# A change to a kernel

A Trainium2 kernel in raw Bass. Each change is traced through the code before it is run; then its result is given, and at the end why.

## The inputs

From the reference program:

~~~python
D_MODEL = 1024
BATCH = 1
SEQ = 1024
DEPTH = 1
DEC_BATCH = 8
DEC_SEQ = 4
PAST_LEN = 512
PAGE_SIZE = 128
SSM_WIDTH = D_MODEL // 2
SSM_GROUP = 16
N_SSM_GROUPS = SSM_WIDTH // SSM_GROUP
SSM_STATE = 64
N_HEADS = 8
HEAD_DIM = 64
ATTN_WIDTH = N_HEADS * HEAD_DIM
N_IDX_HEADS = 8
IDX_DIM = 64
TOPK_MAX = 256
Q_BLOCK = 128
N_BUCKETS = 32
MAX_DISTANCE = 128
D_FF = 4 * D_MODEL
EPS = 1e-6
IN_SPLITS = (SSM_WIDTH, ATTN_WIDTH, ATTN_WIDTH, ATTN_WIDTH, N_IDX_HEADS * IDX_DIM, IDX_DIM, N_IDX_HEADS, D_MODEL, D_MODEL)
D_IN = SSM_WIDTH + 3 * ATTN_WIDTH + N_IDX_HEADS * IDX_DIM + IDX_DIM + N_IDX_HEADS + 2 * D_MODEL
kernel_name = 'hybrid_s5_dsa_gated_decode_step'
~~~

## The kernel

This version passes the check below. Parts that the changes do not touch are left out, as marked.

~~~python
import math
from contextlib import ExitStack
import numpy as np
import concourse.bass as bass
from concourse import mybir
P = 128
D = 1024
KD = D // P
SEQ = 1024
NB, NS = 8, 4
T = SEQ + NB * NS
NT = SEQ // P + 1
H, HD = 8, 64
AW = H * HD
# ... lines 15 to 29 left out
TH = T // 3
# ... lines 31 to 50 left out
def own(i):
    return slice(0, P) if i < NT - 1 else slice(P - NB * NS, P)
# ... lines 53 to 66 left out
def hybrid_kernel(nc, a, outs):
# ... lines 68 to 70 left out
    def sem(name):
        return nc.alloc_semaphore(name=name)
# ... lines 73 to 89 left out
    def view_r(name, off, *dims):
        n = int(np.prod(dims))
        x = nc.alloc_sbuf_tensor_at(name, [P, n], F32R, offset=ARENA_AT + 4 * off)
        return shaped(x[:, :], dims)
    def f32(x):
        return x.bitcast(F32)
    def split_mm(out, lhs, rhs, start, stop, more=False):
        nc.tensor.matmul(out, lhs[0], rhs[0], start=start, stop=False, skip_group_check=more)
        nc.tensor.matmul(out, lhs[0], rhs[1], start=False, stop=False, skip_group_check=more)
        return nc.tensor.matmul(out, lhs[1], rhs[0], start=False, stop=stop, skip_group_check=more)
    def scratch(name, shape):
        return nc.dram_tensor(name, shape, F32, kind="Internal").ap()
    u_dram = scratch("u_dram", [AW, L, UC])
# ... lines 103 to 124 left out
    hT = (view_r("h_hi", 2200, KD, T), view_r("h_lo", 10648, KD, T))
    WC = 256
    w_raw = [view(19096 + 4096 * q, KD, WC) for q in range(2)]
    w_low = [view_r(f"w_lo{q}", 19096 + 4096 * q, KD, WC) for q in range(2)]
    w_high = [view_r(f"w_hi{q}", 21144 + 4096 * q, KD, WC) for q in range(2)]
# ... lines 130 to 245 left out
    with nc.Block() as block:
# ... lines 247 to 253 left out
        root_done = sem("s1_root")
# ... lines 255 to 399 left out
        def _(pool):
# ... lines 401 to 412 left out
            for n in range(2 * NT):
                i, k4 = divmod(n, 2)
                at_ = (slice(None), slice(4 * k4, 4 * k4 + 4), slice(i * P, i * P + tw(i)))
# ... lines 416 to 424 left out
        def _(act):
# ... lines 426 to 430 left out
            def root(i):
                act.wait_ge(mean_done, i + 1)
                n = tw(i)
                nc.scalar.activation(rstd[0:n, i:i + 1], rstd[0:n, i:i + 1], ACT.Sqrt).then_inc(root_done, 1)
# ... lines 435 to 439 left out
            def u_out(k):
# ... lines 441 to 446 left out
                if part == 2:
                    smp = bank[:, cn * L:TH].rearrange("p (b t) -> p t b", t=NS)
# ... lines 449 to 499 left out
            for n in range(3):
                act.wait_ge(mm_done, n + 1)
                cols = slice(TH * n, TH * (n + 1))
                bank = psum[:, (4 + n) % 6, 0:TH]
# ... lines 504 to 514 left out
            for n in range(12):
                m, t3 = divmod(n, 3)
# ... lines 517 to 520 left out
                nc.scalar.activation(qiT[:, m, TH * t3:TH * (t3 + 1)], psum[:, (7 + n) % 6, 0:TH], ACT.Copy).then_inc(ev_done, 1)
# ... lines 522 to 575 left out
        def _(dve):
# ... lines 577 to 587 left out
            def scale(i):
                n = tw(i)
                dve.wait_ge(root_done, i + 1)
# ... lines 591 to 744 left out
            for z in range(2):
                q = slice(32 * z, 32 * z + GI)
# ... lines 747 to 750 left out
            def select_weights():
                dve.wait_ge(wcol_in, 16 * BG * H)
                for g in range(NG):
                    for b in range(BG):
                        rb = slice(HR * b, HR * (b + 1))
# ... lines 756 to 777 left out
        def _(pe):
            mm, tr = nc.tensor.matmul, nc.tensor.transpose
# ... lines 780 to 790 left out
            def project_u(n):
# ... lines 792 to 798 left out
                for k in range(KD):
                    last = split_mm(psum[:, 2 + n % 4, 0:TH], w_parts(m // 2, k, P * (m % 2), P * (m % 2 + 1)),
                                    h_parts(k, TH * part, TH * (part + 1)), k == 0, k == KD - 1)
# ... lines 802 to 823 left out
            def bias_rows(h):
                if h >= 2:
                    pe.wait_ge(bias_ev, h - 1)
                mm(psum[:, 6 + h % 2, 0:3 * P], relbb[0:NBUCK, h, :], onehot[0:NBUCK, :],
# ... lines 828 to 830 left out
            def project(n):
                c = 2 if n < 3 else 3 + (n - 3) // 6
                m, t3 = (0, n) if n < 3 else ((n - 3) // 3 % 2, (n - 3) % 3)
# ... lines 834 to 837 left out
                for k in range(KD):
                    last = split_mm(psum[:, (4 + n) % 6, 0:TH], w_parts(c, k, P * m, P * (m + 1)),
                                    h_parts(k, TH * t3, TH * (t3 + 1)), k == 0, k == KD - 1)
# ... lines 841 to 868 left out
            for n in range(0, G // 4, 2):
                if n >= 4:
                    pe.wait_ge(kern_ev, n - 2)
                for q in range(4):
                    for r in range(2):
                        for z in range(2):
                            half = slice(64 * z, 64 * z + 64)
                            last = mm(psum[0:GI, (n + z) % 4, q * P:(q + 1) * P], Bb[half, r, 4 * (n // 2) + q, :],
# ... lines 877 to 879 left out
            def project_v(n, k):
                if n >= 1 and k == 0:
                    pe.wait_ge(v_out, n)
                last = split_mm(psum[:, 6, 0:WC], h_parts(k, tok0(n), tok0(n) + P), w_parts(5, k, 0, WC),
# ... lines 884 to 893 left out
            def prompt_units(p):
# ... lines 895 to 899 left out
                for n0 in range(0, nk_, 512):
                    n1 = min(nk_, n0 + 512)
                    for odd in range(2):
                        half = slice(64 * odd, 64 * odd + 64)
                        last = mm(psum[:, 2 * ((u + odd) % 3) + n0 // 512, 0:n1 - n0], qiT[half, h // 2, i * P:(i + 1) * P],
# ... lines 905 to 915 left out
            def sample_units():
# ... lines 917 to 919 left out
                for g in range(NG):
                    half = slice(HD * g, HD * (g + 1))
                    place = 2 * ((2 * SAMPLE + g) % 3)
                    for s_ in range(BG):
                        mm(psum[HR * s_:HR * (s_ + 1), place, :], qiS[half, BG * g + s_].rearrange("p h t -> p (h t)"),
                           kbT[s_][half, :], start=True, stop=True, tile_position=(HD * g, HR * s_))
                    for s_ in range(BG):
                        at_ = SEQ + NS * (BG * g + s_)
                        last = mm(psum[HR * s_:HR * (s_ + 1), place + 1, 0:NS],
                                  qiS[half, BG * g + s_].rearrange("p h t -> p (h t)"), kiT[half, at_:at_ + NS],
                                  start=True, stop=True, tile_position=(HD * g, HR * s_))
                    last.then_inc(unit_mm, 1)
            def sample_sums():
                pe.wait_ge(sel_done, NB)
                pe.wait_ge(relu_done, 2 * SAMPLE + 2)
                for g in range(NG):
                    for n0, n1 in ((0, PAST), (PAST, LS)):
                        last = mm(psum[0:NB * NS, SUMS + n0 // PAST, 0:n1 - n0], wsel[:, g, :], Rb[g][:, n0:n1],
                                  start=(g == 0), stop=(g == NG - 1))
                last.then_inc(sacc_done, 1)
            for pair in range(PAIRS):
                if pair == SAMPLE:
                    sample_units()
                else:
                    prompt_units(2 * pair if pair < SAMPLE else 2 * pair - 2)
                if pair == PAIRS - 1:
                    sample_sums()
                for n, k in V_OF_PAIR[pair]:
                    project_v(n, k)
                if pair in PAGE_OF_PAIR:
                    pages_T(PAGE_OF_PAIR[pair])
    nc.clear_and_free_semaphores([
        *x_in, par_loaded, g1_in, ident_done, zeroed, sq_done, mean_done, root_done, x_scaled,
        xT_done, sc_done, h_hi_done, h_lo_done, par_T, c_T, c_ev, dt_done, act_par, par_ready, u_mm, u_ev, u_st,
        tabs, kern_mm, kern_ev, kern_st, bt_T, *bt_ev, relb_done, bias_mm, bias_ev, *bias_st, dve_chain,
        pt_in, *pg_in, wi_st, v_mm, v_out, *v_st,
        wcol_in, ki_st, mm_done, ev_done, kw_T, kw_ev, wsc_done, qiS_done, unit_mm, relu_done, acc_done, pT_done, pT_ev,
        sacc_done, sel_done])
    nc.all_engine_barrier()
    st_in = view(45304 + WC, 2, P)
    Uy = view(36568, G, YC)
    M = view(40952, G, P)
    turn = view(36568, 2, GP, NC)
    turn_t = [view(o, GP * (NC // 2)) for o in (40664, 41688)]
# ... lines 964 to 969 stand in the diff
    gst = view(45048, 2, TH)
    y2 = view(32344, 4, T)
    so = view(31640, 4 * P)
    Yt = view(45860, 4, L, YC)
    Tb = view(36856, H, 2 * P)
    qT = view(39832, 4, T)
    kT = view(44056, 4, T)
    ys_raw = view(2200, 4, T)
    ysG = (view_r("ys_hi", 6424, 4, T), view_r("ys_lo", 2200, 4, T))
    masks = view(50600, 2 * (SC_WORDS // 4)).bitcast(BF16)
    WIDE = NT - 3
    wide_masks = view(50600 + sc_off[WIDE] // 2, (keys_of(WIDE) + keys_of(WIDE + 1)) // 2)
    NTK = NT - FIRST
    bits = [small(NTK) for _ in range(2)]
    keep_b, thr_b = (x.bitcast(I32) for x in bits)
    thr_f = bits[1]
    cnt = small(NTK)
    kvec = small(NTK)
    need = small(NTK)
    allow = small(NTK)
    allow2 = small(NTK)
    nudge = small(NTK)
    ONE_ULP = 2.0 ** -24 * (1 + 2.0 ** -12)
    ACT_TILES = (3, 6, 7)
    ALONE = 3
    H4 = WC // HD
    msq = small(2, H4)
    tb_in = sem("tb_in")
    def mask_of(i):
        return masks[0:tw(i), sc_off[i]:sc_off[i] + keys_of(i)]
    def counting(i):
        return all_scores[0:tw(i), 0:keys_of(i)] if i >= WIDE else wide_masks[0:tw(i), 0:keys_of(i)]
    def rounds_by_v(n):
        return ALONE + max(0, (n - 1) // 2)
    def rounds_by_gate(j):
        if j < 6:
            return ALONE + 4 + (2 * j) // 3
        if j < 27:
            return SCAN_AT + (j - 6) // 2
        return min(32, SCAN_AT + 10 + (4 * (j - 27)) // 5)
    def skew(h, rows_, cols):
# ... lines 1011 to 1017 stand in the diff
    V0 = [n if n < VA else I0 + 1 + n - VA for n in range(NT)]
    G0 = I0 + 1 + NT - VA
    Y0 = G0 + len(GJ)
    Q0 = Y0 + len(VSETS)
    L0 = Q0 + len(QJ)
    BANKS = 6
    SCAN_AT = 11
    def k_stores(n, slot):
        return len([m for m in range(2 * NT, n) if m % 3 == slot])
    with nc.Block() as block:
        mm_done = sem("s3_mm")
        out_done = sem("s3_out")
        m_zero = sem("s3_m_zero")
        m_in = sem("s3_m_in")
        uy_in = sem("s3_uy_in")
        st_loaded = sem("s3_st_loaded")
        pool_chain = sem("s3_pool_chain")
        turned = sem("s3_turned")
        scanned = sem("s3_scanned")
        v_st = [sem("s3_v_st0"), sem("s3_v_st1")]
        g_st = [sem("s3_g_st0"), sem("s3_g_st1")]
        ys_st = [sem("s3_ys_st0"), sem("s3_ys_st1")]
        yt_in = [sem(f"s3_yt_in{m}") for m in range(4)]
        gelu_done = sem("s3_gelu")
        state_T = sem("s3_state_T")
        so_done = sem("s3_so")
        so_st = sem("s3_so_st")
        masked = sem("s3_masked")
        thr_done = sem("s3_thr")
        act_counted = sem("s3_act_counted")
        dve_chain = sem("s3_dve_chain")
        sq_done = sem("s3_sq")
        mean_done = sem("s3_mean")
        root_done = sem("s3_root")
        bank_free = sem("s3_bank_free")
        nrm_done = sem("s3_nrm")
        T_done = sem("s3_T")
# ... lines 1055 to 1060 stand in the diff
        def _(sp):
            for n in range(NT):
                sp.wait_ge(out_done, V0[n] + 1)
                sp.dma_start(rows(nv, n)[:, WC:2 * WC], vst[own(n), n % 2, :]).then_inc(v_st[n % 2], 16)
                if n == VA - 1:
                    sp.wait_ge(v_st[1], 16)
                    for r, name in enumerate(("state_ssm_re", "state_ssm_im")):
                        sp.dma_start(st_in[:, r, :], a[name].rearrange("l b (g h) s -> (l b g) (h s)", h=2)).then_inc(st_loaded, 16)
            load_w(sp, 8)
            for n, (c, m, t3) in enumerate(GJ):
                if n % 6 == 5:
                    sp.wait_ge(mm_done, G0 + n + 1)
                    load_w(sp, 9 + c)
                sp.wait_ge(out_done, G0 + n + 1)
                sp.dma_start(gate_dram[2 * c + m, :, TH * t3:TH * (t3 + 1)], gst[:, n % 2, :]).then_inc(g_st[n % 2], 16)
                t = n - len(GJ) + L + 5
                if t == 0:
                    sp.wait_ge(m_zero, 1)
                if 0 <= t < L:
                    b = L - 1 - t
                    sp.dma_start(M[GI * b:GI * (b + 1), :, GI * t:P],
                                 kern_dram[:, :, 0:P - GI * t]).then_inc(m_in, 16)
                    sp.dma_start(Uy[GI * t:GI * (t + 1), :, :],
                                 u_dram.rearrange("(g i) t c -> t i g c", i=GI)[L - 1 - t][:, :, 0:YC]).then_inc(uy_in, 16)
            for z in range(2):
                gs = slice(G // 2 * z, G // 2 * (z + 1))
                sp.wait_ge(out_done, Y0 + (6, len(VSETS))[z])
                for t in range(L):
                    sp.dma_start(ys_dram.rearrange("g o t c -> t o g c")[t][:, gs],
                                 Uy[GI * t:GI * (t + 1), gs, :]).then_inc(ys_st[z], 16)
            sp.wait_ge(so_done, 1)
            for r in range(2):
                sp.dma_start((sre_p, sim_p)[r].rearrange("l b (g h) s -> (l b g) (h s)", h=2),
# ... lines 1094 to 1104 left out
            sp.dma_start(wglu, a["w_glu"].rearrange("l (k p) e -> p (l k) e", p=P)).then_inc(wglu_in, 16)
            for n, (which, c, i) in enumerate(QJ):
# ... lines 1107 to 1109 left out
                if which:
                    sp.wait_ge(nrm_done, n + 1)
                    sp.dma_start(rows(nk, i)[:, WC * c:WC * (c + 1)], nrm[own(i), n % 3, :]).then_inc(k_st[n % 3], 16)
# ... lines 1113 to 1116 left out
            for q in range(3):
                sp.wait_ge(k_st[q], 16 * k_stores(len(QJ), q))
        @block.gpsimd
        def _(pool):
            tt = nc.gpsimd.tensor_tensor
# ... lines 1122 to 1128 left out
            pool.wait_ge(out_done, I0 + 1)
            start = [S[:, r, :, NC + 1:NC + 1 + NB] for r in range(2)]
            late = [S[:, r, :, NC + 2 + NB:SC] for r in range(2)]
            a4 = [aps4[:, r, :].unsqueeze(2).broadcast_to([P, GP, NB]) for r in range(2)]
            t1, t2 = (x[:, 0:GP * NB].rearrange("p (g b) -> p g b", b=NB) for x in turn_t)
            for r, (x, y, op) in enumerate(((start[0], start[1], ALU.subtract), (start[1], start[0], ALU.add))):
                link(tt(t1, a4[0], x, ALU.mult))
                link(tt(t2, a4[1], y, ALU.mult))
                link(tt(t1, t1, t2, op))
                link(tt(ends[:, r].rearrange("p b g -> p g b"), t1, late[r], ALU.add))
            link(pool.memset(turn[:, 0, :, 0:1], 1.0))
            link(pool.memset(turn[:, 1, :, 0:1], 0.0))
            for k in range(7):
                if k == 6:
                    split_low(pool, 8)
                lo = 1 << k
                n = lo - 1
                link(pool.tensor_copy(turn[:, :, :, lo], phase[:, :, k, :]))
                if not n:
                    continue
                er, ei = (phase[:, r, k, :].unsqueeze(2).broadcast_to([P, GP, n]) for r in range(2))
                fr, fi = (turn[:, r, :, 1:lo] for r in range(2))
                t1, t2 = (x[:, 0:GP * n].rearrange("p (g c) -> p g c", c=n) for x in turn_t)
                link(tt(t1, fr, er, ALU.mult))
                link(tt(t2, fi, ei, ALU.mult))
                link(tt(turn[:, 0, :, lo + 1:2 * lo], t1, t2, ALU.subtract))
                link(tt(t1, fr, ei, ALU.mult))
                link(tt(t2, fi, er, ALU.mult))
                link(tt(turn[:, 1, :, lo + 1:2 * lo], t1, t2, ALU.add))
            pool.memset(mark, 0.0).then_inc(turned, 1)
            for n in range(9, 13):
                split_low(pool, n)
            pool.wait_ge(scanned, 1)
# ... lines 1162 to 1167 stand in the diff
            def count_until(r_end):
                while counted[0] < r_end:
                    act.wait_ge(thr_done, counted[0] + 1)
                    for i in ACT_TILES:
                        j = i - FIRST
                        nc.scalar.activation(mask_of(i), scores(i), ACT.Sign, bias=thr_f[:, j:j + 1], scale=-1.0,
                                             accum_out=cnt[:, j:j + 1]).then_inc(act_counted, 1)
                    counted[0] += 1
            def take_v(n):
                act.wait_ge(mm_done, V0[n] + 1)
                if n >= 2:
                    act.wait_ge(v_st[n % 2], 16 * (n // 2))
                nc.scalar.activation(vst[own(n), n % 2, :], psum[own(n), V0[n] % BANKS, 0:WC], ACT.Copy).then_inc(out_done, 1)
            split_high(act, 7)
            for n in range(VA):
                take_v(n)
            for n, (half, g0, cnt_) in enumerate(VSETS):
                act.wait_ge(mm_done, S0 + n + 1)
                for r in range(2):
                    ins = nc.scalar.activation(S[64 * half:64 * half + 64, r, g0:g0 + cnt_, 1:SC],
                                               psum[64 * r:64 * r + 64, (S0 + n) % BANKS, 0:cnt_ * UC]
                                               .rearrange("p (g c) -> p g c", c=UC), ACT.Copy)
                ins.then_inc(out_done, 1)
            act.wait_ge(mm_done, I0 + 1)
            act.wait_ge(out_done, I0)
            for r in range(2):
                ins = nc.scalar.activation(S[:, r, :, NC + 1:NC + 1 + NB].rearrange("p g b -> p b g"),
                                           psum[:, I0 % BANKS, r * P:(r + 1) * P].rearrange("p (b g) -> p b g", g=GP), ACT.Copy)
            ins.then_inc(out_done, 1)
            for n in range(VA, NT):
                count_until(rounds_by_v(n))
                take_v(n)
            for b in range(2):
                act.wait_ge(v_st[b], 16 * len(range(b, NT, 2)))
            split_high(act, 8)
            for j, (c, m, t3) in enumerate(GJ):
                n = G0 + j
                count_until(rounds_by_gate(j))
                act.wait_ge(mm_done, n + 1)
                if j >= 2:
                    act.wait_ge(g_st[j % 2], 16 * (j // 2))
                nc.scalar.activation(gst[:, j % 2, :], psum[:, n % BANKS, 0:TH], ACT.Sigmoid).then_inc(out_done, 1)
                if j % 6 == 1 and c:
                    split_high(act, 8 + c)
            for s_, (half, g0, cnt_) in enumerate(VSETS):
                n = Y0 + s_
                act.wait_ge(mm_done, n + 1)
                nc.scalar.activation(Uy.rearrange("p (g h) c -> p h g c", h=2)[:, half, g0:g0 + cnt_, :],
                                     psum[:, n % BANKS, 0:cnt_ * YC].rearrange("p (g c) -> p g c", c=YC),
                                     ACT.Copy).then_inc(out_done, 1)
            act.wait_ge(state_T, 1)
            nc.scalar.activation(so[0:GP, 0:2 * P], psum[0:GP, 6, 0:2 * P], ACT.Copy)
            nc.scalar.activation(so[:, 2 * P:4 * P], psum[:, 6, 2 * P:4 * P], ACT.Copy).then_inc(so_done, 1)
            def root(n):
                r = own(QJ[n][2])
                act.wait_ge(mean_done, n + 1)
                nc.scalar.activation(msq[r, n % 2, :], msq[r, n % 2, :], ACT.Sqrt).then_inc(root_done, 1)
            def evac_T(n):
                which, c, i = QJ[n]
                act.wait_ge(T_done, n + 1)
# ... lines 1228 to 1233 stand in the diff
                    act.wait_ge(mean_done, n - 1)
                nc.scalar.activation(sqb[own(i), n % 2, :], psum[own(i), (Q0 + n) % BANKS, 0:WC], ACT.Square).then_inc(sq_done, 1)
                if n % NT == 1:
                    if 16 + n // NT < len(CHUNKS):
                        split_high(act, 16 + n // NT)
                root(n)
                if n == 2:
                    for z in range(2):
                        act.wait_ge(ys_st[z], 16 * L)
                if n in (2 * NT, 2 * NT + 6):
                    for mm_ in range(n // (2 * NT + 6) * 2, n // (2 * NT + 6) * 2 + 2):
                        act.wait_ge(yt_in[mm_], 16)
                        nc.scalar.activation(y2[:, mm_, 0:SEQ].rearrange("p (c t) -> p t c", t=L), Yt[:, mm_, :, 0:NC],
# ... lines 1247 to 1258 stand in the diff
                nc.scalar.activation(sgl[:, j % 2, :], psum[:, n % BANKS, 0:TH], ACT.Sigmoid).then_inc(sig_done, 1)
        @block.tensor
        def _(pe):
            mm, tr = nc.tensor.matmul, nc.tensor.transpose
            def bank_of(n):
                if n >= BANKS:
                    p_ = n - BANKS
                    if p_ < Q0:
                        pe.wait_ge(out_done, p_ + 1)
                    elif p_ < L0:
                        pe.wait_ge(bank_free, p_ - Q0 + 1)
                    else:
                        pe.wait_ge(sig_done, p_ - L0 + 1)
                return psum[:, n % BANKS, :]
            def by_tokens(n, c, i):
                out = bank_of(n)
                if i == 0:
                    pe.wait_ge(w_lo_done, c + 1)
                for k in range(KD):
                    last = split_mm(out[:, 0:WC], h_parts(k, tok0(i), tok0(i) + P), w_parts(c, k, 0, WC), k == 0, k == KD - 1)
                last.then_inc(mm_done, 1)
            def transposes(n):
                i = QJ[n][2]
                r, w = own(i), tw(i)
                pe.wait_ge(nrm_done, n + 1)
                if n >= 2:
                    pe.wait_ge(T_ev, n - 1)
                else:
                    pe.wait_ge(so_done, 1)
                for m in range(2):
                    last = tr(psum[:, 6 + n % 2, m * P:m * P + w], nrm[r, n % 3, m * P:(m + 1) * P], ident[r, r])
                last.then_inc(T_done, 1)
# ... lines 1291 to 1293 left out
            for s_, (half, g0, cnt_) in enumerate(VSETS):
                out = bank_of(S0 + s_)
                for q in range(cnt_):
                    last = mm(out[:, q * UC:(q + 1) * UC],
# ... lines 1298 to 1304 left out
            last.then_inc(mm_done, 1)
            for n in range(VA, NT):
                by_tokens(V0[n], 6, n)
            for j, (c, m, t3) in enumerate(GJ):
                out = bank_of(G0 + j)
                if j % 6 == 0:
                    pe.wait_ge(w_lo_done, 7 + c + 1)
                for k in range(KD):
                    last = split_mm(out[:, 0:TH], w_parts(7 + c, k, P * m, P * (m + 1)),
                                    h_parts(k, TH * t3, TH * (t3 + 1)), k == 0, k == KD - 1)
                last.then_inc(mm_done, 1)
            pe.wait_ge(scanned, 1)
            pe.wait_ge(m_in, 16 * L)
            pe.wait_ge(uy_in, 16 * L)
            for s_ in range(0, len(VSETS), 2):
                _, g0, cnt_ = VSETS[s_]
                outs = [bank_of(Y0 + s_ + z) for z in range(2)]
                for q in range(cnt_):
                    for z in range(2):
                        g = 2 * (g0 + q) + z
                        mm(outs[z][:, q * YC:(q + 1) * YC], M[:, g, :], Uy[:, g, :], start=True, stop=False)
                    for r in range(2):
                        for z in range(2):
                            rs = slice(64 * z, 64 * z + 64)
                            last = mm(outs[z][:, q * YC:(q + 1) * YC], Ct[rs, r, g0 + q, 1:L + 1, :], S[rs, r, g0 + q, 0:YC],
                                      start=False, stop=(r == 1))
                            if q == cnt_ - 1 and r == 1:
                                last.then_inc(mm_done, 1)
            for r in range(2):
                tr(psum[0:GP, 6, r * P:(r + 1) * P], finp[:, r, :], ident)
                last = tr(psum[:, 6, (2 + r) * P:(3 + r) * P], ends[:, r].rearrange("p b g -> p (b g)"), ident)
            last.then_inc(state_T, 1)
            for n, (which, c, i) in enumerate(QJ):
# ... lines 1338 to 1353 stand in the diff
            chain = [0]
            def link(ins):
                chain[0] += 1
                ins.then_inc(dve_chain, 1)
                dve.wait_ge(dve_chain, chain[0])
            base_p = psum[:, 7, 0:NTK].bitcast(I32)
            allow_p = psum[:, 7, 16:16 + NTK]
            r8_p = psum[:, 7, 32:32 + GP]
            tiles = list(range(FIRST, NT))
            link(v.memset(cnt, 0.0))
            link(v.memset(kvec, float(TOPK)))
            link(v.memset(kvec[:, NTK - 1:NTK], float(TOPKS)))
            for j, i in enumerate(tiles):
                k_ = TOPK if i < NT - 1 else TOPKS
                v.memset(allow[:, j:j + 1], float(keys_of(i) - k_))
                link(v.memset(allow2[:, j:j + 1], float(keys_of(i) - (2 * k_ if i in ACT_TILES else k_))))
            link(v.tensor_copy(allow_p, allow2))
            link(v.tensor_copy(r8_p, r8))
            def count(op, of):
                for j, i in enumerate(tiles):
                    if i in of:
                        ins = v.tensor_scalar(mask_of(i), scores(i), thr_f[0:tw(i), j:j + 1], None, op, ALU.add,
                                              accum_out=cnt[0:tw(i), j:j + 1])
                return ins
            def frame(z):
                pairs = slice(GP // 2 * z, GP // 2 * (z + 1))
                return [S[:, r, pairs, 1:1 + NC] for r in range(2)] + [turn[:, r, pairs, :] for r in range(2)]
            ta, tb, tc, td = rot
            def into_real(z):
                sr, si, cr, ci = frame(z)
                v.tensor_tensor(ta, cr, sr, ALU.mult)
                link(v.tensor_tensor(tb, ci, si, ALU.mult))
                link(v.tensor_tensor(ta, ta, tb, ALU.add))
# ... lines 1387 to 1437 left out
            past = slice(0, NTK - 1)
# ... lines 1439 to 1448 left out
                link(v.tensor_tensor_scan(c, m_, m_, 0.0, ALU.add, ALU.max))
                link(v.scalar_tensor_tensor(m_, c, need[0:w, j:j + 1], m_, ALU.is_le, ALU.mult))
                link(v.scalar_tensor_tensor(m_, s_, thr_f[0:w, j:j + 1], m_, ALU.is_le, ALU.subtract))
                if i < NT - 1:
                    link(v.tensor_scalar(m_, m_, -HIDE, None, ALU.mult))
            v.memset(mark, 0.0).then_inc(masked, 1)
            def stat(n):
                r = own(QJ[n][2])
                ms = msq[r, n % 2, :]
                dve.wait_ge(sq_done, n + 1)
                if n >= 2:
                    dve.wait_ge(bank_free, n - 1)
                link(v.tensor_reduce(ms, sqb[r, n % 2, :].rearrange("p (h d) -> p h d", d=HD), AX.X, ALU.add))
                link(v.tensor_scalar(ms, ms, 1.0 / HD, EPS, ALU.mult, ALU.add))
                v.reciprocal(ms, ms).then_inc(mean_done, 1)
            def apply(n):
                which, c, i = QJ[n]
                r = own(i)
                w = tw(i)
                dve.wait_ge(root_done, n + 1)
                if n >= 3:
                    dve.wait_ge(T_done, n - 2)
                    if k_stores(n, n % 3):
                        dve.wait_ge(k_st[n % 3], 16 * k_stores(n, n % 3))
                out = nrm[r, n % 3, :].rearrange("p (h d) -> p h d", d=HD)
                v.tensor_tensor(out, psum[r, (Q0 + n) % BANKS, 0:WC].rearrange("p (h d) -> p h d", d=HD),
                                msq[r, n % 2, :].unsqueeze(2).broadcast_to([w, H4, HD]), ALU.mult).then_inc(bank_free, 1)
                dve.wait_ge(bank_free, n + 1)
                g = (qg, kg)[which]
                v.tensor_tensor(out, out, g[r, :].unsqueeze(1).broadcast_to([w, H4, HD]), ALU.mult).then_inc(nrm_done, 1)
            for n in range(len(QJ)):
                stat(n)
                if n:
# ... lines 1482 to 1494 stand in the diff
    vnew = [view(31640 + AW * b, AW) for b in range(5)]
    Pb = view(34712, 2, SEQ)
    PTs = [view(o + 512 * n, 4, P) for o in (32664, 21144) for n in range(4)]
    inv_b = [view(o, H, HD) for o in (25240, 25752)]
    inv_T = [view(o, 4, P) for o in (26264, 26776)]
    Kp = [view(o, NPG, AW) for o in (19096, 6424, 14872, 21144, 27544, 39832, 19096, 21144)]
    Vp = [view(o, NPG, AW) for o in (23192, 8472, 16920, 25240, 29592, 41880, 23192, 25240)]
    Qbd = view(48280, NB, 4, H * NS)
    TbS = view(49304, P + NS)
    eselb = view(49436, P).bitcast(BF16).rearrange("p (b h t) -> p b h t", h=H, t=NS)
    rsum = small(NT - 1, H)
    nmax = small(2)
    nmax2 = small(2, 2)
    k_in = [sem(f"k_in{q}") for q in range(NB)]
    v_in = [sem(f"v_in{q}") for q in range(NB)]
    PAIRS = [(i, m) for i in range(NT - 1) for m in range(4)]
    NPAIR = len(PAIRS)
    WIDE_ROWS = 4
    U_WIDE = 4 * WIDE_ROWS
    ON_ACT, ON_DVE = 0, 1
    groups = []
    p_groups = []
    inv_group = {}
    for u, (i, m) in enumerate(PAIRS):
        p_groups.append([])
        for hh in range(2):
            for b0 in range(0, i + 1, 4):
                eng = hh if i < WIDE_ROWS else (ON_ACT if b0 else ON_DVE)
                p_groups[u].append(len(groups))
                groups.append((u, hh, b0, min(4, i + 1 - b0), eng))
        if i and m == (1 if i < WIDE_ROWS else 0):
            inv_group[i - 1] = len(groups)
# ... lines 1527 to 1567 left out
    with nc.Block() as block:
# ... lines 1569 to 1596 left out
        def _(pool):
# ... lines 1598 to 1601 left out
            for m in range(4):
                for half in range(2):
                    rs, h = slice(64 * half, 64 * half + 64), 2 * m + half
# ... lines 1605 to 1607 left out
        def _(pe):
            mm, tr = nc.tensor.matmul, nc.tensor.transpose
# ... lines 1610 to 1620 left out
            def products(u, n0, last_span):
                i, m = PAIRS[u]
                n1 = min(keys_of(i), n0 + 512)
                for hh in range(2):
                    rs = slice(64 * hh, 64 * hh + 64)
                    ins = mm(psum[:, row_bank(u, hh) + n0 // 512, 0:n1 - n0], qT[rs, m, i * P:(i + 1) * P], kT[rs, m, n0:n1],
# ... lines 1627 to 1629 left out
            def logits(u):
# ... lines 1631 to 1635 left out
                if i < FIRST:
                    for hh in range(2):
                        mm(psum[:, row_bank(u, hh), i * P:(i + 1) * P], identb, trib, start=False,
                           stop=True).then_inc(qk_done, 1)
            def bank_free(g):
# ... lines 1641 to 1646 left out
            def turn_p(u, n):
# ... lines 1648 to 1650 left out
                bank_free(g)
# ... lines 1652 to 1654 left out
            def values(u, j0, j1):
# ... lines 1656 to 1666 left out
                for j in range(j0, j1):
                    for hh in range(2):
                        h = 2 * m + hh
                        g = [g for g in p_groups[u] if groups[g][1] == hh][j // 4]
                        last = mm(psum[64 * hh:64 * hh + 64, values_bank(i), m * P:(m + 1) * P],
# ... lines 1672 to 1675 left out
            def inverses(i):
                g = inv_group[i]
                bank_free(g)
# ... lines 1679 to 1833 left out
    o_sb = view(36264, AW)
# ... lines 1835 to 1838 left out
    wbh = [view_r(f"wb_hi{q}", o, 2, 4, P) for q, o in enumerate((37800, 40792))]
    wbl = [view_r(f"wb_lo{q}", o, 2, 4, P) for q, o in enumerate((36776, 41816))]
# ... lines 1841 to 1847 left out
    def own_rows(y, g, half):
        cols = slice(SEQ + NS * BG * g, SEQ + NS * BG * (g + 1))
# ... lines 1850 to 1854 left out
    with nc.Block() as block:
# ... lines 1856 to 1895 left out
        def _(pe):
            mm, tr = nc.tensor.matmul, nc.tensor.transpose
# ... lines 1898 to 1906 left out
            def logits(g):
                if g:
                    pe.wait_ge(exp_done, g)
                for n0, n1 in ((0, 512), (512, LS)):
                    mm(psum[:, 2 + n0 // 512, 0:n1 - n0], eselb[0:HR, BG * g:BG * (g + 1)].rearrange("p b h t -> p (b h t)"),
# ... lines 1912 to 1914 left out
                for n0, n1 in ((0, 512), (512, LS)):
                    for m in range(4):
                        for b in range(BG):
                            last = mm(psum[HR * b:HR * (b + 1), 2 + n0 // 512, 0:n1 - n0], Qbd[:, BG * g + b, m, :],
# ... lines 1919 to 1928 left out
            def values(g):
# ... lines 1930 to 1935 left out
                for j in range(NPG):
                    for b in range(BG):
                        mm(psum[HR * b:HR * (b + 1), 7, :], PTb[:, j, HR * b:HR * (b + 1)], Vp[BG * g + b][:, j, :],
                           start=(j == 0), stop=False, tile_position=(0, HR * b))
                for b in range(BG):
                    last = mm(psum[HR * b:HR * (b + 1), 7, :], PTb[0:NS, NPG, HR * b:HR * (b + 1)],
# ... lines 1942 to 2079 left out
    mixT = (view_r("mix_hi", 19800, KD, T), view_r("mix_lo", 28248, KD, T))
    gates = view(42840, 2, 2, T)
    prod = view(47064, 2, 2, TH)
    mix = view(48472, 2, TH)
# ... lines 2084 to 2086 left out
    woh = [view_r(f"wo_hi{q}", o, KD, WQ) for q, o in enumerate((38744, 40792))]
    wol = [view_r(f"wo_lo{q}", o, KD, WQ) for q, o in enumerate((36696, 42840))]
# ... lines 2089 to 2096 left out
    def wo_half(z):
        return slice(KD // 2 * z, KD // 2 * (z + 1))
    MJ = [(m, t3) for m in range(KD) for t3 in range(3)]
# ... lines 2100 to 2120 left out
    def mixing_tensor(pe):
        for n, (m, t3) in enumerate(MJ):
            if t3 == 0:
# ... lines 2124 to 2126 left out
            cols = slice(TH * t3, TH * (t3 + 1))
            for r, y in enumerate((ysG, yaT)):
                for k in range(4):
                    last = split_mm(psum[:, 2 * (n % 4) + r, 0:TH], (wbh[m % 2][:, r, k, :], wbl[m % 2][:, r, k, :]),
                                    (y[0][:, k, cols], y[1][:, k, cols]), k == 0, k == 3)
            last.then_inc(m8_mm, 1)
    def mixing_scalar(act):
# ... lines 2134 to 2139 left out
        for n, (m, t3) in enumerate(MJ):
            act.wait_ge(mix_done, n + 1)
            nc.scalar.activation(mixT[0][:, m, TH * t3:TH * (t3 + 1)], mix[:, n % 2, :], ACT.Copy).then_inc(m8_hi, 1)
            if t3 == 2 and m + 2 < KD:
                split_w(m + 2)
            if (m, t3) == (KD - 1, 0):
# ... lines 2146 to 2149 left out
    def mixing_gpsimd(pool):
# ... lines 2151 to 2154 left out
        for n, (m, t3) in enumerate(MJ):
            cols = slice(TH * t3, TH * (t3 + 1))
# ... lines 2157 to 2159 left out
            if t3 == 2 and m + 2 < KD:
                split_w(m + 2)
            if (m, t3) == (KD - 1, 0):
# ... lines 2163 to 2166 left out
    def mixing_vector(dve):
        v = nc.vector
        for n, (m, t3) in enumerate(MJ):
            cols = slice(TH * t3, TH * (t3 + 1))
            dve.wait_ge(m8_mm, n + 1)
            dve.wait_ge(g_in[m % 2], 32 * (m // 2 + 1))
            for r in range(2):
                if n >= 2:
                    dve.wait_ge(mix_done, n - 1)
                ins = v.tensor_tensor(prod[:, n % 2, r, :], psum[:, 2 * (n % 4) + r, 0:TH], gates[:, m % 2, r, cols],
# ... lines 2177 to 2202 left out
    bh = [view_r(f"b_hi{j}", at, KH, TF) for j, at in enumerate(B_AT)]
    bl = [view_r(f"b_lo{j}", at + KH * TF, KH, TF) for j, at in enumerate(B_AT)]
    t2raw = view(B_AT[T4] + KH * TF, KH, TF)
    halves = (slice(0, TQ), slice(TQ, TF))
# ... lines 2207 to 2219 left out
    ua = {at: (view_r(f"ua_hi{at}", at, KH, P), view_r(f"ua_lo{at}", at + KH * P, KH, P)) for at in sorted({*E_AT, *R_AT})}
# ... lines 2221 to 2269 left out
    dah = [view_r(f"da_hi{q}", o, 2, EH) for q, o in enumerate(S_AT)]
    dal = [view_r(f"da_lo{q}", o + 2 * EH, 2, EH) for q, o in enumerate(S_AT)]
    dbh = [view_r(f"db_hi{q}", o + 4 * EH, 2, TF) for q, o in enumerate(S_AT)]
    dbl = [view_r(f"db_lo{q}", o + 4 * EH + 2 * TF, 2, TF) for q, o in enumerate(S_AT)]
# ... lines 2274 to 2301 left out
    with nc.Block() as block:
        mm_done = sem("s9_mm")
        T_done = sem("s9_T")
        T_ev = sem("s9_T_ev")
# ... lines 2306 to 2311 left out
        root_done = sem("s9_root")
# ... lines 2313 to 2361 left out
        def _(sp):
            w_o = a["w_o"].rearrange("l (k p) e -> p (l k) e", p=P)
            def store_x1(n):
                c, q, z = OJ[n]
                sp.wait_ge(x1_done, n + 1)
                at_ = (slice(None), 2 * c + z, slice(TQ * q, TQ * (q + 1)))
# ... lines 2368 to 2377 left out
            def load_raw_d(d):
                for j, (k0, e0) in enumerate(((0, 0), (1, 0), (0, 1), (1, 1))):
                    cols = slice(EH * e0, EH * (e0 + 1))
# ... lines 2381 to 2403 left out
            for i in range(16):
# ... lines 2405 to 2407 left out
                if 0 <= n < 9:
                    sp.wait_ge(T_done, n + 1)
# ... lines 2410 to 2490 left out
            for n in range(20):
                e, t0, w, wp = piece(n)
                cols = slice(EH * e, EH * (e + 1))
# ... lines 2494 to 2506 left out
        def _(pe):
            def residual(n):
                c, g = divmod(n, 3)
                if n:
                    pe.wait_ge(T_ev, n)
# ... lines 2512 to 2517 left out
                last.then_inc(T_done, 1)
            def unit(n):
# ... lines 2520 to 2524 left out
                for k in range(KD):
# ... lines 2526 to 2529 left out
                    f, cols = slice(P * z, P * (z + 1)), slice(TQ * q, TQ * (q + 1))
                    last = split_mm(psum[:, n % 4, 0:TQ], (woh[c % 2][:, k, f], wol[c % 2][:, k, f]),
# ... lines 2532 to 2538 left out
            def up(n):
# ... lines 2540 to 2569 left out
                for u in range(2):
                    for k in range(KH):
                        cols = slice(TQ * u, TQ * (u + 1))
                        last = split_mm(psum[:, 2 * b + u, 0:TQ], (s[0][:, k, :], s[1][:, k, :]),
# ... lines 2574 to 2576 left out
            def down(n, mt):
# ... lines 2578 to 2592 left out
                f = slice(P * mt, P * (mt + 1))
                for u in range(2):
                    cols = slice(TQ * u, TQ * (u + 1))
                    for k in range(2):
                        last = split_mm(psum[:, 2 * mt + u, 0:TQ], (dah[j][:, k, f], dal[j][:, k, f]),
# ... lines 2598 to 2658 left out
        def _(act):
            def residual(n):
                c, g = divmod(n, 3)
                w = min(XG, T - XG * g)
                act.wait_ge(T_done, n + 1)
                for z in range(2):
                    ins = nc.scalar.activation(xT[:, 2 * c + z, XG * g:XG * g + w], psum[:, 4 + z, 0:w], ACT.Copy)
                ins.then_inc(T_ev, 1)
# ... lines 2667 to 2674 left out
            def root(q):
                act.wait_ge(mean_done, q + 1)
                x = rs[:, TQ * q:TQ * (q + 1)]
                nc.scalar.activation(x, x, ACT.Sqrt).then_inc(root_done, 1)
# ... lines 2679 to 2684 left out
            def high_b(j, src, cols=slice(0, TF)):
# ... lines 2686 to 2866 left out
        def _(pool):
            tt = nc.gpsimd.tensor_tensor
            def add_square(n):
# ... lines 2870 to 2875 left out
                tt(acc[:, q, :], acc[:, q, :], sqr[:, added_before(n) % 2, :], ALU.add).then_inc(acc_done, 1)
            def split_wo(c):
                for z in range(2):
                    pool.wait_ge(wo_hi_done, 2 * c + z + 1)
                    tt(wol[c % 2][:, wo_half(z)], wo[:, wo_half(z)], f32(woh[c % 2][:, wo_half(z)]),
                       ALU.subtract).then_inc(wo_lo_done, 1)
            def low_u(n):
                pool.wait_ge(ua_hi, high_count(n))
                tt(slot_u(n)[1], src_u(n), f32(slot_u(n)[0]), ALU.subtract).then_inc(ua_lo, 1)
            def low_d(n):
                pool.wait_ge(da_hi, n + 1)
                tt(dal[n % SLOTS], src_d(n), f32(dah[n % SLOTS]), ALU.subtract).then_inc(da_lo, 1)
            def sums_d(d, which):
# ... lines 2889 to 2891 left out
                if which == 1:
                    for j in (2, 3):
                        pool.wait_ge(raw_d_in[j], 16 * (d + 1))
                    tt(s_d[0], w21, w22, ALU.add).then_inc(sd_done, 1)
                    pool.wait_ge(sd_done, 4 * d + 1)
                    pool.wait_ge(raw_d_in[0], 16 * (d + 1))
                    tt(s_d[1], s_d[0], w11, ALU.subtract).then_inc(sd_done, 1)
                if which == 3:
                    if d:
                        pool.wait_ge(da_lo, 7 * d)
                    tt(s_d[2], w11, w21, ALU.subtract).then_inc(sd_done, 1)
                if which == 4:
                    pool.wait_ge(da_lo, 7 * d + 4)
                    tt(s_d[3], w12, s_d[1], ALU.subtract).then_inc(sd_done, 1)
# ... lines 2906 to 2932 left out
            for mt in range(4):
                pool.wait_ge(drained, 4 * (ND - 5) + mt + 1)
                tt(CA[Z][:, mt, :], CA[Z][:, mt, :], U2a[:, mt, :], ALU.add).then_inc(z_added, 1)
        @block.vector
        def _(dve):
# ... lines 2938 to 2943 left out
            def add(n):
                c, q, z = OJ[n]
                dve.wait_ge(mm_done, n + 1)
                dve.wait_ge(T_ev, 3 * c + (0, 1, 2, 2)[q] + 1)
# ... lines 2948 to 2954 left out
            def scale(q, part=range(KD)):
                dve.wait_ge(root_done, q + 1)
# ... lines 2957 to 3198 left out
~~~

## The check

Each version is built for the chip and then run in the instruction-level simulator with its race detector on. The run must end, and the outputs must be finite and agree with the reference within bounds. A version can fail by a data race, a semaphore race, a deadlock, NaN or inf, wrong values, a read of memory that it has not written, or a refusal by the build. The simulator fills memory that was never written with NaN and refuses most reads of bytes that still belong to an earlier tile. The race detector takes semaphore waits and drains, with what follows from them, as order. Queue order serves between TensorE's matmuls and transposes, except in the row-tile case below; on another engine it does not order a compute instruction's write after an earlier compute instruction's read, whatever the distance. It also counts as data races, when nothing orders them, two engines on one PSUM bank and 32-partition quadrant, reads included; two matmuls from different row tiles of one tiling mode into one bank and quadrant; and two Pool instructions in which different Q7 cores both read or both write the same 16 partitions, the cores being counted from each operand's start partition. A wait on an engine's compute instruction covers its earlier compute instructions. Most reads of SBUF or PSUM bytes last written under another tensor's name are refused, padding included.

## Change 1, to the kernel above

~~~diff
--- before.py
+++ after.py
@@ -964,6 +964,11 @@
     rot = [view(40664 + GP // 2 * NC * n, GP // 2, NC) for n in range(4)]
     vst = view(45304, 2, WC)
     wglu = view(27288, 4, AW)
+    wglu_lo = view_r("wglu_lo", 27288, 4, AW)
+    wglu_hi = [view_r(f"wglu_hi{z}", o, 2, AW) for z, o in enumerate((26008, 48280))]
+    y2_at = (23192, 6424, 9240)
+    y2_hi = [view_r(f"y2_hi{t}", o, 4, TH) for t, o in enumerate(y2_at)]
+    y2_lo = [view_r(f"y2_lo{t}", o + 4 * TH, 4, TH) for t, o in enumerate(y2_at)]
     sgl = view(29336, 2, TH)
     nrm = view(30360, 3, WC)
     sqb = view(31128, 2, WC)
@@ -1011,7 +1016,7 @@
         return bass.AP(tensor=bias_dram.tensor, offset=h * P * 3 * P + P - 1, ap=[[3 * P - 1, rows_], [1, cols]])
     GJ = [(c, m, t3) for c in range(8) for m in range(2) for t3 in range(3)]
     QJ = [(which, c, i) for which in range(2) for c in range(2) for i in range(NT)]
-    LJ = [(m, t3) for m in range(4) for t3 in range(3)]
+    LJ = [(m, t3) for t3 in range(3) for m in range(4)]
     VA = 3
     S0 = VA
     I0 = S0 + len(VSETS)
@@ -1055,6 +1060,10 @@
         T_ev = sem("s3_T_ev")
         k_st = [sem(f"s3_k_st{q}") for q in range(3)]
         wglu_in = sem("s3_wglu")
+        wg_hi_done = sem("s3_wg_hi")
+        wg_lo_done = sem("s3_wg_lo")
+        y2_hi_done = sem("s3_y2_hi")
+        y2_lo_done = sem("s3_y2_lo")
         sig_done = sem("s3_sig")
         glu_done = sem("s3_glu")
         @block.sync
@@ -1162,6 +1171,11 @@
             pool.memset(M, 0.0).then_inc(m_zero, 1)
             for n in range(13, len(CHUNKS)):
                 split_low(pool, n)
+            for z in range(2):
+                pool.wait_ge(wg_hi_done, z + 1)
+                tt(wglu_lo[:, 2 * z:2 * z + 2], wglu[:, 2 * z:2 * z + 2], f32(wglu_hi[z]), ALU.subtract).then_inc(wg_lo_done, 1)
+            pool.wait_ge(y2_hi_done, 1)
+            tt(y2_lo[0], y2[:, :, 0:TH], f32(y2_hi[0]), ALU.subtract).then_inc(y2_lo_done, 1)
         @block.scalar
         def _(act):
             counted = [ALONE]
@@ -1228,6 +1242,9 @@
                 nc.scalar.activation((qT, kT)[which][:, 2 * c:2 * c + 2, i * P:i * P + tw(i)],
                                      psum[:, 6 + n % 2, 0:2 * P].rearrange("p (m t) -> p m t", t=P)[:, :, 0:tw(i)],
                                      ACT.Copy, scale=1.0 if which else HD ** -0.5).then_inc(T_ev, 1)
+            def high_y2(t):
+                act.wait_ge(gelu_done, 8)
+                nc.scalar.activation(y2_hi[t], y2[:, :, TH * t:TH * (t + 1)], ACT.Copy).then_inc(y2_hi_done, 1)
             for n, (which, c, i) in enumerate(QJ):
                 act.wait_ge(mm_done, Q0 + n + 1)
                 if n >= 2:
@@ -1247,12 +1264,21 @@
                                              ACT.Gelu_apprx_tanh).then_inc(gelu_done, 1)
                         nc.scalar.activation(y2[:, mm_, SEQ:T].rearrange("p (b t) -> p t b", t=NS), Yt[:, mm_, 0:NS, NC + 1:YC],
                                              ACT.Gelu_apprx_tanh).then_inc(gelu_done, 1)
+                if n in (3 * NT + 1, 3 * NT + 3):
+                    z = (n - 3 * NT) // 3
+                    act.wait_ge(wglu_in, 16)
+                    act.wait_ge(gelu_done, 8)
+                    nc.scalar.activation(wglu_hi[z], wglu[:, 2 * z:2 * z + 2], ACT.Copy).then_inc(wg_hi_done, 1)
+                if n == 3 * NT + 5:
+                    high_y2(0)
                 if n >= 3:
                     evac_T(n - 3)
-            for n in range(len(QJ) - 3, len(QJ)):
-                evac_T(n)
+            for t in (1, 2):
+                high_y2(t)
             for j, (m, t3) in enumerate(LJ):
                 n = L0 + j
+                if j < 3:
+                    evac_T(len(QJ) - 3 + j)
                 act.wait_ge(mm_done, n + 1)
                 if j >= 2:
                     act.wait_ge(glu_done, j - 1)
@@ -1338,16 +1364,18 @@
                 by_tokens(Q0 + n, 15 + 2 * which + c, i)
                 if n >= 3:
                     transposes(n - 3)
-            for n in range(len(QJ) - 3, len(QJ)):
-                transposes(n)
-            pe.wait_ge(wglu_in, 16)
-            pe.wait_ge(gelu_done, 8)
+            pe.wait_ge(wg_lo_done, 2)
             for j, (m, t3) in enumerate(LJ):
                 out = bank_of(L0 + j)
+                if m == 0:
+                    pe.wait_ge(y2_lo_done, t3 + 1)
+                f = slice(P * m, P * (m + 1))
                 for k in range(4):
-                    last = mm(out[:, 0:TH], wglu[:, k, m * P:(m + 1) * P], y2[:, k, TH * t3:TH * (t3 + 1)],
-                              start=(k == 0), stop=(k == 3))
+                    last = split_mm(out[:, 0:TH], (wglu_hi[k // 2][:, k % 2, f], wglu_lo[:, k, f]),
+                                    (y2_hi[t3][:, k, :], y2_lo[t3][:, k, :]), k == 0, k == 3)
                 last.then_inc(mm_done, 1)
+                if j < 3:
+                    transposes(len(QJ) - 3 + j)
         @block.vector
         def _(dve):
             v = nc.vector
@@ -1482,13 +1510,17 @@
                     apply(n - 1)
             apply(len(QJ) - 1)
             dve.wait_ge(gelu_done, 8)
+            for t in (1, 2):
+                dve.wait_ge(y2_hi_done, t + 1)
+                v.tensor_tensor(y2_lo[t], y2[:, :, TH * t:TH * (t + 1)], f32(y2_hi[t]), ALU.subtract).then_inc(y2_lo_done, 1)
             for j, (m, t3) in enumerate(LJ):
                 dve.wait_ge(sig_done, j + 1)
                 cols = slice(TH * t3, TH * (t3 + 1))
                 v.tensor_tensor(ys_raw[:, m, cols], y2[:, m, cols], sgl[:, j % 2, :], ALU.mult).then_inc(glu_done, 1)
     spent = [tb_in, mm_done, out_done, m_zero, m_in, uy_in, st_loaded, pool_chain, turned, scanned, *v_st, *g_st, *ys_st,
              *yt_in, gelu_done, state_T, so_done, so_st, masked, thr_done, act_counted, dve_chain, sq_done, mean_done,
-             root_done, bank_free, nrm_done, T_done, T_ev, *k_st, wglu_in, sig_done, glu_done]
+             root_done, bank_free, nrm_done, T_done, T_ev, *k_st, wglu_in, wg_hi_done, wg_lo_done, y2_hi_done, y2_lo_done,
+             sig_done, glu_done]
     ya_raw = view(10648, 4, T)
     yaT = (view_r("ya_hi", 14872, 4, T), view_r("ya_lo", 10648, 4, T))
     vsb = view(27544, NT - 1, AW)
~~~

### Trace

**1. Inventory, in diff order.**
- Views: `wglu_lo` on `wglu`'s bytes; `wglu_hi[0..1]`; `y2_hi`/`y2_lo` for three column thirds.
- `LJ` becomes t3-major, still 12 entries.
- Four semaphores: `wg_hi_done`, `wg_lo_done`, `y2_hi_done`, `y2_lo_done`.
- Pool tail: two wglu low halves, then `y2_lo[0]`.
- Act: `high_y2`; wglu high halves at n = 28 and 30; `high_y2(0)` at n = 32; `high_y2(1)` and `(2)` after the loop; the last three `evac_T` move into the LJ loop.
- PE: waits on `wglu_in` and `gelu_done` removed, waits on `wg_lo_done` and `y2_lo_done` added, `split_mm` used, last three `transposes` moved after LJ groups 0 to 2.
- DVE: `y2_lo[1]` and `y2_lo[2]` before the gating loop.
- `spent`: the four new names.

**2. Addresses, in words.** T = 1056 and TH = 352.
- `wglu_lo` is 27288..29336, exactly `wglu`.
- `wglu_hi` is 26008..27032 and 48280..49304.
- Third 0 of y2: hi 23192..24600, lo 24600..26008. Third 1: hi 6424..7832, lo 7832..9240. Third 2: hi 9240..10648, lo 10648..12056.
- `y2` is 32344..36568, and `ys_raw` 2200..6424. Neither meets the new views.

**3. Do the slot-1 weight bytes die in time?** Slot 1 covers 23192..27288. QJ uses chunks 15, 16, 17, 18. The slot choice is in left-out lines; by the two-buffer naming chunk 17 would be slot 1 and 18 slot 0. Chunk 17 serves n = 18..26. Act writes `wglu_hi[0]` at n = 28, after `act.wait_ge(mm_done, Q0 + n + 1)`, so those matmuls are finished. `y2_hi[0]` comes at n = 32. Pool's `y2_lo[0]` follows `pool.wait_ge(y2_hi_done, 1)`, so it inherits that order.

**4. Does `wglu_hi[1]` overwrite live Yt or kT?** kT is 44056..48280, ending where it starts. With L = 8 and a YC of 137, Yt is 45860..50244, so Yt[2] and Yt[3] overlap it. They are read by the gelus at n = 24. The write is at n = 30 after `act.wait_ge(gelu_done, 8)`, and eight is two increments for each of four `mm_`. That wait orders the write after those reads, which queue order alone would not.

**5. Are the hT bytes free for thirds 1 and 2?** The last hT reads are the matmuls of n = 35. Act has waited for their `mm_done` in that trip before `high_y2(1)`. DVE's low writes wait for `y2_hi_done` 2 and 3. This is ordered.

**6. In-place wglu split.** Act reads half z and increments `wg_hi_done`; Pool waits z + 1, then reads the raw half and writes the same half under `wglu_lo`. Half 0 does not touch half 1. PE waits `wg_lo_done` 2 and reads under the new names that Act and Pool wrote. The removed `wglu_in` wait follows through Act's wait, Act's increment and Pool. All shapes are [P,2,512] or [P,4,352] on both sides. Pool operands are SBUF only, all starting at partition 0.

**7. Can the moved transposes deadlock?** Group j = 0 needs `bank_free` 31, `wg_lo_done` 2 and `y2_lo_done` 1; none needs transposes(33). Then transposes(33) needs `nrm_done` 34 and `T_ev` 32; evac_T(31) ran at Act n = 34. Act j = 0 runs evac_T(33) on `T_done` 34, then waits for the group's `mm_done`, already issued. transposes(35) needs `T_ev` 34, given by that evac_T(33). DVE apply(35) needs `T_done` 33, met by transposes(32) at PE n = 35. Transposes use banks 6 and 7; LJ groups use 0 to 5. No cycle appears.

**8. `y2_hi_done`.** Only Act increments it, for t = 0, 1, 2 in order. Pool's wait for 1 and DVE's for 2 and 3 each name a definite increment.

**9. `y2_lo_done`.** Who increments it? Pool: `tt(y2_lo[0], ...).then_inc(y2_lo_done, 1)`. DVE: `v.tensor_tensor(y2_lo[t], ...).then_inc(y2_lo_done, 1)` for t = 1 and 2. The reader is `pe.wait_ge(y2_lo_done, t3 + 1)` at m == 0, that is j = 0, 4, 8 with values 1, 2, 3.

The wait for 1 is meant for Pool's increment. Can DVE's t = 1 increment come first? Pool needs `y2_hi_done` 1; DVE needs 2. Act gives 1 and then 2 without waiting for Pool between them. The Trainium skill's overview page says engines run in parallel and synchronise only through semaphores, so Act's order does not order Pool's completion before DVE's.

Does another chain order them? DVE before its t = 1 write has passed apply(35): `root_done` 36, `T_done` 33, `k_st`, then `gelu_done` 8. `T_done` 33 comes from transposes(32), which PE issues before `pe.wait_ge(wg_lo_done, 2)` and before any `y2_lo_done` wait. Had it been 34, transposes(33) would sit behind group 0. It is 33, so no path runs from Pool's `y2_lo[0]` to DVE's increment.

Hence `y2_lo_done` can reach 1, or even 2, from DVE alone while Pool is still writing 24600..26008. PE group 0 could then read those bytes early. The wait for 2 is ambiguous as well: Pool plus one DVE increment, or two DVE increments. Only the wait for 3 names a full set.

**10. Remaining places.** Gating reads `y2` after the retained `dve.wait_ge(gelu_done, 8)`; the splits only read `y2`. The sgl reuse rule with `glu_done` j - 1 is independent of the LJ order. `spent` lists all four new semaphores. Nothing further turns up.

**11. Weighing.** Space, names, slot reuse and progress hold as far as the printed lines show. The fault is the semaphore shared by Pool and DVE, whose increments have no mutual order while PE waits on partial counts. It is structural, so a detector based on ordering should meet it even when Pool happens to finish first. The resulting `y2_lo[0]` read is a possible data race, but its cause is a wait that different increments can meet. The forecast is a semaphore race at PE's first `y2_lo_done` wait.

Verdict before the run: it fails with a semaphore race (chance of passing: 6 in 100).

### Result

The version failed with a semaphore race.

~~~text
SemaphoreRace: DVE (I-8102) increments semaphore 147:s3_y2_lo from 1 to 2 and is not ordered after PE (I-6895)'s wait for it >= 1, which can be met by Pool (I-3573) (incremented it to 1) and also by this update: on hardware the wait may pass after either.
~~~

## Trying a fix

Step 9 found this: PE's wait for s3_y2_lo >= 1, meant for Pool (I-3573), can be met by DVE (I-8102), which nothing orders after Pool. A repair must order each DVE increment behind the counted ones; DVE waiting for t does so without another semaphore.

~~~diff
--- before.py
+++ after.py
@@ -1513,4 +1513,5 @@
             for t in (1, 2):
                 dve.wait_ge(y2_hi_done, t + 1)
+                dve.wait_ge(y2_lo_done, t)
                 v.tensor_tensor(y2_lo[t], y2[:, :, TH * t:TH * (t + 1)], f32(y2_hi[t]), ALU.subtract).then_inc(y2_lo_done, 1)
             for j, (m, t3) in enumerate(LJ):
~~~

DVE's increment to 2 now follows Pool's to 1, and its increment to 3 follows the one to 2, so each PE wait counts one definite set. Pool's first increment needs only Act's high halves and no DVE low half, so no cycle is expected. The remaining risk is a second fault behind this one, in slot reuse or the moved transposes, which rest partly on left-out lines; it weighs little against the trace. Chance of passing: 86 in 100.

The patched version passed the check.

The run confirms that the added wait closes the race; nothing was run on a chip. It is a cure, but adds more order than needed: DVE's t = 1 subtraction can no longer overlap Pool's `tt(y2_lo[0], ...)`. A semaphore of Pool's own would avoid that, so the attempt's "must order each DVE increment behind the counted ones" is too strict: on a shared semaphore, order after PE's wait would also be safe, and separate semaphores need neither order between Pool and DVE. The forecast's "needs only Act's high halves" is false: Pool first passes `pool.wait_ge(scanned, 1)` and its `split_low` calls, though none needs DVE's low halves.

## Why change 1 failed

The rule that decides the case: where every increment of the semaphore is 1, as here, an increment that a wait for at least a count did not count is safe only if it is ordered after the wait, or after the increments that the wait counted. The message applies it; DVE's update was neither.

Before the change nothing split `y2`. PE waited for `gelu_done` 8, the full count, raised by Act alone.

A chip could be harmed. The overview page says engines run in parallel and synchronise only through semaphores, so group 0 could read `y2_lo[0]` while Pool writes it (not run).

The trace in hindsight. The forecast was right, by the real cause, and step 9 decided it. Recounted: `gelu_done` 8, `bank_free` 31, `T_ev` 32 and 34, and the view ends 26008 and 12056 hold. Step 3 leaned on a slot choice in left-out lines, and said so; step 4's L and YC are not printed either, though the view sizes fit them. The patched version settles steps 3 to 7 as far as the check goes, since the views and the moved transposes stand there unchanged. The wait for 2, also doubted in step 9, stands there with one definite set: Pool's increment and DVE's first, with DVE's second ordered after both.

To carry over. When a change splits the production of numbered pieces between two engines, check whether a consumer's partial-count wait on a shared semaphore can be met by the other engine's increment; trace each producer's waits for a chain that orders the uncounted increment after the counted ones, or after the wait itself.
